# A change to a kernel

A Trainium2 kernel in Tile. Each change is traced through the code before it is run; then its result is given, and at the end why.

## The inputs

From the reference program:

~~~python
D_MODEL = 1024
BATCH = 1
SEQ = 1024
DEPTH = 2
GRID_W = 64
CTX_LEN = 256
HD = 64
D_A = D_MODEL // 2
D_B = D_MODEL - D_A
H_A = D_A // (2 * HD)
H_B = D_B // HD
QBLK = 128
WIN_R = 8
WIN_C = 16
ROPE_THETA = 10000.0
D_RNN = D_MODEL
N_RG_BLOCKS = 8
RG_BW = D_RNN // N_RG_BLOCKS
RG_C = 8.0
CONV_RNN = 4
D_FF = ((8 * D_MODEL // 3 + 127) // 128) * 128
CONV_FFN = 3
N_EVEN = (DEPTH + 1) // 2
N_ODD = DEPTH // 2
DEEPNORM_ALPHA = (2 * DEPTH) ** 0.25
DEEPNORM_BETA = (8 * DEPTH) ** -0.25
NORM_EPS = 1e-5
kernel_name = 'hybrid_diffattn_natten_rglru_dit'
_drawn_inputs = setup_inputs
def setup_inputs(seed: int = 0) -> dict:
    key = jax.random.key(seed)
    keys = list(jax.random.split(key, 40))
    f32 = jnp.float32
    def nrm(shape, scale):
        return jax.random.normal(keys.pop(), shape, f32) * scale
    u = jax.random.uniform(keys.pop(), (N_ODD, 2, D_RNN), f32, 0.81, 0.998)
    s = u ** (1.0 / RG_C)
    beta = DEEPNORM_BETA
    return {
        'x': nrm((BATCH, SEQ, D_MODEL), 1.0),
        'c': nrm((BATCH, D_MODEL), 1.0),
        'ctx': nrm((BATCH, CTX_LEN, D_MODEL), 1.0),
        'c_ctx': nrm((D_MODEL,), 1.0),
        'ada_w': nrm((DEPTH, D_MODEL, 6 * D_MODEL), 0.5 * D_MODEL ** -0.5),
        'ada_b': nrm((DEPTH, 6 * D_MODEL), 0.01),
        'ln1_g': 1.0 + nrm((DEPTH, D_MODEL), 0.02),
        'ln1_b': nrm((DEPTH, D_MODEL), 0.02),
        'ln2_g': 1.0 + nrm((DEPTH, D_MODEL), 0.02),
        'ln2_b': nrm((DEPTH, D_MODEL), 0.02),
        'ffn_w_up': nrm((DEPTH, D_MODEL, 2 * D_FF), D_MODEL ** -0.5),
        'ffn_conv_w': nrm((DEPTH, CONV_FFN, 2 * D_FF), CONV_FFN ** -0.5),
        'ffn_conv_b': nrm((DEPTH, 2 * D_FF), 0.01),
        'ffn_w_down': nrm((DEPTH, D_FF, D_MODEL), beta * D_FF ** -0.5),
        'att_w_in': nrm((N_EVEN, D_MODEL, 3 * (D_A + D_B)), D_MODEL ** -0.5),
        'att_w_out': nrm((N_EVEN, D_A + D_B, D_MODEL), beta * (D_A + D_B) ** -0.5),
        'diff_lq1': nrm((N_EVEN, HD), 0.1),
        'diff_lk1': nrm((N_EVEN, HD), 0.1),
        'diff_lq2': nrm((N_EVEN, HD), 0.1),
        'diff_lk2': nrm((N_EVEN, HD), 0.1),
        'diff_subln_g': 1.0 + nrm((N_EVEN, 2 * HD), 0.02),
        'na_rpb': nrm((N_EVEN, H_B, 2 * WIN_R - 1, 2 * WIN_C - 1), 0.02),
        'rnn_w_in': nrm((N_ODD, D_MODEL, 2 * D_RNN), D_MODEL ** -0.5),
        'rnn_conv_w': nrm((N_ODD, CONV_RNN, D_RNN), CONV_RNN ** -0.5),
        'rnn_conv_b': nrm((N_ODD, D_RNN), 0.01),
        'rg_a_param': jnp.log(s) - jnp.log1p(-s),
        'rg_wa': nrm((N_ODD, 2, N_RG_BLOCKS, RG_BW, RG_BW), RG_BW ** -0.5),
        'rg_ba': nrm((N_ODD, 2, N_RG_BLOCKS, RG_BW), 0.01),
        'rg_wx': nrm((N_ODD, 2, N_RG_BLOCKS, RG_BW, RG_BW), RG_BW ** -0.5),
        'rg_bx': nrm((N_ODD, 2, N_RG_BLOCKS, RG_BW), 0.01),
        'rnn_w_out': nrm((N_ODD, D_RNN, D_MODEL), beta * D_RNN ** -0.5),
    }
def setup_inputs(seed=0):
    import zlib
    import numpy as np
    out = dict(_drawn_inputs(seed))
    spreads = {}
    factors = {'ctx': 3.754,
     'ada_b': 5.01,
     'ffn_conv_b': 34.593,
     'diff_lq1': 8.0,
     'diff_lk1': 8.0,
     'diff_lq2': 8.0,
     'diff_lk2': 8.0,
     'diff_subln_g': 52.436,
     'na_rpb': 64.0,
     'rnn_conv_b': 8.0,
     'rg_ba': 64.0,
     'rg_bx': 64.0}
    for name, (base, spread) in spreads.items():
        noise = np.random.default_rng([zlib.crc32(name.encode()), seed]).standard_normal(out[name].shape)
        drawn = base * np.exp(spread * noise) if base else spread * noise
        out[name] = jnp.asarray(drawn.astype(out[name].dtype))
    for name, factor in factors.items():
        out[name] = (out[name] * factor).astype(out[name].dtype)
    return out
~~~

## The kernel

This version passes the check below. Parts that the changes do not touch are left out, as marked.

~~~python
import itertools
from functools import partial
from contextlib import ExitStack
import numpy as np
import concourse.bass as bass
import concourse.tile as tile
from concourse import mybir
F32 = mybir.dt.float32
F32R = mybir.dt.float32r
AF = mybir.ActivationFunctionType
ALU = mybir.AluOpType
AX = mybir.AxisListType
PSUM = bass.MemoryType.PSUM
DRAM = bass.MemoryType.DRAM
P = 128
D = 1024
KD = D // P
TL = 1024
TC = 256
T = TL + TC
NT = T // P
NTL = TL // P
GW = 64
DFF = 2816
KF = DFF // P
ALPHA = float(np.float32((2 * 2) ** 0.25))
EPS = 1e-5
LAM0 = 0.8 - 0.6
NEG = -1e30
CHUNKS = ((0, 512), (512, 512), (1024, 256))
LCHUNKS = CHUNKS[:2]
KEEP = 2
KEEP_LAST = 3
FINISH = "PPPPMMDD"
C_LN = 0
C_FC = C_LN + 64
C_RC = C_FC + 352
C_RG = C_RC + 40
C_END = C_RG + 48
class Kernel:
    def __init__(self, nc, tc, es, a):
# ... lines 42 to 47 left out
        self.ring = self.pool(es, "ring", 3)
        self.aring = None
        d = es.enter_context(tc.tile_pool(name="dram", bufs=1, space=DRAM))
        self.qk_s = [d.tile([P, T], F32, name=f"qk_s{i}", tag=f"qk_s{i}") for i in range(16)]
        self.v_s = d.tile([NT, P, D], F32, name="v_s", tag="v_s")
        self.att_s = d.tile([KD, P, T], F32, name="att_s", tag="att_s")
        self.g_s = d.tile([KF, P, T], F32, name="g_s", tag="g_s")
        self.x_s = [d.tile([NT, P, D], F32, name=f"x_s{i}", tag=f"x_s{i}") for i in range(3)]
        self.gate_s = d.tile([2, 2, KD, 2, P], F32, name="gate_s", tag="gate_s")
        self.r_s = d.tile([KD, P, TL], F32, name="r_s", tag="r_s")
    def pool(self, es, name, bufs, space=bass.MemoryType.SB, **kw):
        return es.enter_context(self.tc.tile_pool(name=name, bufs=bufs, space=space,
                                                  reuse_waits="tile", **kw))
    def ld(self, out, in_):
        i = self.nc.sync.dma_start(out=out, in_=in_)
        if self.ld_key:
            self.in_turn(self.ld_key, i)
    def st(self, out, in_):
        return self.nc.sync.dma_start(out=out, in_=in_)
    def in_turn(self, key, first, last=None):
        if key in self.turns:
            self.after(first, self.turns[key])
        self.turns[key] = last or first
    def after(self, ins, prev):
        self.tc.add_manual_dep(ins.ins, prev.ins.name, mybir.DependencyInfo(
            mybir.DependencyClass.NoSync, mybir.DependencyReason.DATA), reason="order")
    def split(self, raw, h, l, sub=None):
        self.cast = self.nc.scalar.copy(h, raw)
        (sub or self.nc.vector).tensor_sub(l, raw, h.bitcast(F32))
    def load_split(self, pool, src, shape, tag, rbufs, bufs, sub=None, cast=None):
        raw = pool.tile(shape, F32, name=tag + "r", tag=tag + "r", bufs=rbufs)
        h = pool.tile(shape, F32R, name=tag + "h", tag=tag + "q", bufs=bufs)
        l = pool.tile(shape, F32R, name=tag + "l", tag=tag + "q", bufs=bufs)
        self.ld(raw, src)
        if cast is None:
            self.split(raw, h, l, sub)
        else:
            cast.tensor_copy(h, raw)
            sub.tensor_sub(l, raw, h.bitcast(F32))
        return h, l
    def weight(self, src, shape=(P, KD, P), sub=None, cast=None):
        return self.load_split(self.ring, src, list(shape), "w", 3, 6, sub or self.nc.gpsimd, cast)
    def mm3(self, out, a, b, first=True, last=True, **kw):
        mm = self.nc.tensor.matmul
        i = mm(out, a[0], b[0], start=first, stop=False, **kw)
        mm(out, a[0], b[1], start=False, stop=False, **kw)
        j = mm(out, a[1], b[0], start=False, stop=last, **kw)
        if self.pe_key:
            self.in_turn(self.pe_key, i, j)
    def bcast_row(self, tile_, row):
        self.ld(tile_, row.to_broadcast([P, row.shape[-1]]))
    def setup(self):
        nc, c, a = self.nc, self.const, self.a
        craw = c.tile([P, KD, 2], F32, name="craw")
        self.ld(craw, a["cc"])
        cs = c.tile([P, KD, 2], F32, name="cs")
        nc.scalar.activation(cs, craw, AF.Silu)
        self.s4 = c.tile([P, KD, 4], F32R, name="s4")
        nc.scalar.copy(self.s4[:, :, 0:2], cs)
        nc.vector.tensor_sub(self.s4[:, :, 2:4], cs, self.s4[:, :, 0:2].bitcast(F32))
        self.sel = c.tile([5, 2], F32, name="sel")
        self.ld(self.sel, a["sel"])
        self.ident = c.tile([P, P], F32, name="ident")
        self.cv = c.tile([P, C_END], F32, name="cv")
        self.mhalf = c.tile([P, 1], F32, name="mhalf")
        nc.gpsimd.memset(self.mhalf, -0.5)
        self.modc = [c.tile([P, 6, KD, 2], F32, name=f"modc{l}") for l in range(2)]
        self.modA = [c.tile([P, KD, 2], F32, name=f"modA{i}") for i in range(3)]
        self.modB = [c.tile([P, KD, 2], F32, name=f"modB{i}") for i in range(3)]
    def setup2(self, tmp):
# ... lines 118 to 120 left out
        lq = tmp.tile([P, 4, 64], F32, name="lq")
        self.ld(lq, a["lqk"].unsqueeze(0).to_broadcast([P, 4, 64]))
        self.gv = c.tile([P, 1], F32, name="gv")
        self.ld(self.gv, a["subln"])
        nc.vector.tensor_scalar_mul(self.gv, self.gv, 1.0 - LAM0)
        lp = tmp.tile([P, 2, 64], F32, name="lp")
        ls = c.tile([P, 2], F32, name="ls")
        self.nlam = c.tile([P, 1], F32, name="nlam")
# ... lines 129 to 133 left out
    def lnv(self, l, which):
        return self.cv[:, C_LN + (l * 4 + which) * 8:C_LN + (l * 4 + which) * 8 + 8]
    def fold(self, i, l_ln, ln, l_mod, sh, sc, n=2):
        nc = self.nc
        g = self.lnv(l_ln, ln).unsqueeze(2).to_broadcast([P, KD, n])
        b = self.lnv(l_ln, ln + 1).unsqueeze(2).to_broadcast([P, KD, n])
        m = self.modc[l_mod]
        A, B = self.modA[i][:, :, :n], self.modB[i][:, :, :n]
        nc.vector.tensor_mul(A, m[:, sc, :, :n], g)
        nc.vector.tensor_mul(B, m[:, sc, :, :n], b)
        nc.vector.tensor_add(B, B, m[:, sh, :, :n])
    def ada(self, pool, jobs, b):
        nc = self.nc
        nr = max(2 if l == 0 or part < 2 else 1 for l, part in jobs)
        rows = pool.tile([P, nr, D], F32, name="c_rows")
        self.ld(rows, self.a["c_rows"][:nr].unsqueeze(0).to_broadcast([P, nr, D]))
        nc.scalar.activation(rows, rows, AF.Silu)
        bias = pool.tile([P, 2, 6, KD], F32, name="ada_b")
        self.ld(bias, self.a["ada_b"])
        for l, part in jobs:
            n = 2 if l == 0 or part < 2 else 1
            assert n <= nr
            sums = pool.tile([P, KD, 2], F32, name="sums", tag="sums", bufs=2)
            for k in range(KD):
                w = self.ring.tile([P, D], F32, name="wr", tag="wr")
# ... lines 159 to 168 left out
            if part in (2, 5):
                row = (pool.tile([KD, 2, P], F32, name="row", tag="row") if n == 2 else
                       self.ln.tile([P, 512], F32, name="m", tag="m", bufs=2)[:KD, :2 * P].rearrange(
# ... lines 172 to 178 left out
    def rows_to_channels(self, pool, ps, bias, dsts):
        nc = self.nc
        rows = pool.tile([5, 512], F32, name="ada_rows", tag="ada_rows", bufs=2)
# ... lines 182 to 196 left out
    def alloc_h(self, es, **kw):
        pool = self.pool(es, "h", 1, **kw)
        self.hh = pool.tile([P, KD, T], F32R, name="hh")
        self.hl = pool.tile([P, KD, T], F32R, name="hl")
    def alloc_q(self, es, ctx):
        pool = self.pool(es, "hq", 1, side="right")
        two = lambda name, w=(KD // 2, 512): tuple(pool.tile([P, *w], F32R, name=name + i) for i in "hl")
        self.q = {n: two(n) for n in ("b11", "b21", "b22")}
        self.hc = two("hc", (KD, TC)) if ctx else None
        self.es12 = ExitStack()
        p12 = self.pool(self.es12, "m12", 1, side="right")
        self.m12 = [p12.tile([P, 512], F32, name=f"m12{k}", tag=f"m12{k}") for k in range(KD // 2)]
    def modulate_q(self, ys, t0, fold):
# ... lines 210 to 212 left out
        A, B = self.modA[fold], self.modB[fold]
        for k in range(KD):
# ... lines 215 to 218 left out
            m = (self.m12[k][:, c0:c0 + n] if raw else
                 self.ln.tile([P, 512], F32, name="m", tag="m", bufs=2)[:, :n])
# ... lines 221 to 227 left out
    def sums(self, es):
# ... lines 229 to 233 left out
        tiles = {(n, k): pool.tile([P, 2, 512], F32R, name=n, tag=f"{n}{k}")
                 for n in ("t1", "t2", "t3", "t4") for k in K if n != "t4" or k < 2}
        pool_t = self.pool(es_t, "tq", 1)
        tmp = lambda: pool_t.tile([P, 512], F32, name="tq", tag="tq", bufs=2)
        def parts(n, k, t, sub):
            o = tiles[n, k]
            self.split(t, o[:, 0], o[:, 1], sub)
        def t2(k):
            t, (h, l) = tmp(), part("b11", k)
            nc.vector.tensor_add(t, self.m12[k], h)
            nc.vector.tensor_add(t, t, l)
            parts("t2", k, t, nc.vector)
            return t
        def t4(k, t):
            h, l = part("b21", k)
            nc.vector.tensor_sub(t, h, t)
            nc.vector.tensor_add(t, t, l)
            parts("t4", k, t, nc.gpsimd if k % 2 else nc.vector)
# ... lines 252 to 268 left out
        for k in (2, 3):
            tiles["t4", k] = pool.tile([P, 2, 512], F32R, name="t4", tag=f"t4{k}")
# ... lines 271 to 274 left out
    def block(self, out, w, c0, cn, more=()):
        more = iter(more)
        for k in range(KD):
            self.mm3(out, (w[0][:, k], w[1][:, k]),
                     (self.hh[:, k, c0:c0 + cn], self.hl[:, k, c0:c0 + cn]), k == 0, k == KD - 1)
            next(more, None)
    def qkv(self, esa):
        nc, a = self.nc, self.a
        with ExitStack() as es:
# ... lines 284 to 286 left out
            with ExitStack() as es1:
                vp = self.pool(es1, "vproj", 1)
                wv = []
                def w_v(half, k):
                    raw = self.ring.tile([P, 512], F32, name="wvr", tag="wr")
                    h = vp.tile([P, 512], F32R, name="wvh", tag=f"wvh{k}")
                    lo = vp.tile([P, 512], F32R, name="wvl", tag=f"wvl{k}")
                    self.ld(raw, a["w_v"][half, k])
                    self.split(raw, h, lo, nc.gpsimd)
                    wv.append((h, lo))
                def v_part(half, t, ps, ks):
                    sl = slice(t * P, (t + 1) * P)
                    for k in ks:
                        self.mm3(ps, (hh[:, k, sl], hl[:, k, sl]), wv[8 * half + k], k == 0,
                                 k == KD - 1)
                    if k == KD - 1:
                        v = vp.tile([P, 512], F32, name="v", tag="v", bufs=2)
                        nc.scalar.copy(v, ps)
                        self.st(self.v_s[t, :, half * 512:half * 512 + 512], v)
                self.ld_key, self.pe_key = "start", "start_pe"
                for q in range(4):
                    rows = self.banks(7)
                    for c in range(4):
                        raw = self.sets[0].tile([P, 2, 512], F32, name="ada_raw",
                                                tag=("kh0", "kh1", "kl0", "kl1", "v")[(4 * q + c) % 5])
                        w = [self.ring.tile([P, 2, 512], F32R, name="w" + i, tag="wq", bufs=6)
# ... lines 313 to 331 left out
                    for k in (2 * q, 2 * q + 1):
                        xr = self.sets[0].tile([P, T], F32, name="x_raw",
# ... lines 334 to 358 left out
            with ExitStack() as es1:
                qp = self.pool(es1, "qkproj", 1)
                more = self.ada(qp, [(0, p) for p in (2, 3, 4, 5)] + [(1, 0), (1, 1)], 0)
                cos = qp.tile([P, TL], F32, name="cos")
                sin = qp.tile([P, TL], F32, name="sin")
# ... lines 364 to 368 left out
                for n, i in enumerate((0, 4, 1, 5, 2, 6, 3, 7, 8, 12, 9, 13, 10, 14, 11, 15)):
# ... lines 370 to 379 left out
                    q = qp.tile([P, T], F32, name="q", tag="q")
# ... lines 381 to 387 left out
                    if i < 8:
                        rot = qp.tile([P, TL], F32, name="rot", tag="rot")
# ... lines 390 to 398 left out
    def heads(self, n, out, sub=None):
# ... lines 400 to 403 left out
        v = pool.tile([P, NT, P], F32, name="v", tag="v")
        out.append((parts, v))
        for m in range(2):
            rows = slice(m * 64, m * 64 + 64)
            qr = pool.tile([P, T], F32, name="qr", tag="qr")
            kr = pool.tile([P, T], F32, name="kr", tag="kr")
# ... lines 410 to 412 left out
            qs = pool.tile([P, T], F32R, name="qs", tag=f"qs{m}")
            kh = pool.tile([P, T], F32R, name="kh", tag=f"kh{m}")
            kl = pool.tile([P, T], F32R, name="kl", tag=f"kl{m}")
            parts.append((qs, kh, kl))
            yield
            self.dve(nc.vector.tensor_copy(qs, qr))
            self.pl(nc.gpsimd.tensor_sub(qs[64:128], qr[64:128], qs[64:128].bitcast(F32)))
            yield
            self.dve(nc.vector.tensor_copy(kh, kr))
            if sub is None:
                self.pl(nc.gpsimd.tensor_sub(kl, kr, kh.bitcast(F32)))
            else:
                sub.tensor_sub(kl, kr, kh.bitcast(F32))
        self.ld(v, self.v_s[:, :, n * P:(n + 1) * P].rearrange("t p e -> p t e"))
    def dve(self, ins):
        self.in_turn("att_dve", ins)
    def pl(self, ins):
        self.in_turn("att_pool", ins)
    def act(self, *args, **kw):
        self.in_turn("att_act", self.nc.scalar.activation(*args, **kw))
    def mm(self, *args, **kw):
        self.in_turn("att_pe", self.nc.tensor.matmul(*args, **kw))
    def turn(self, out, in_):
        self.in_turn("att_pe", self.nc.tensor.transpose(out, in_, self.ident))
    def room(self):
        self.rooms = self.rooms % 4 + 1
        i = self.rooms - 1
        return (self.pool_p if i < 2 else self.pool_a).tile([P, T], F32, name="p", tag=f"p{i % 2}")
    def scores(self, out, parts, tq, k0, n):
        qs, kh, kl = parts
        q = qs[:, tq:tq + P]
        self.mm(out, q, kh[:, k0:k0 + n], start=True, stop=False)
        self.mm(out, q, kl[:, k0:k0 + n], start=False, stop=True)
    def attention(self):
        with ExitStack() as es:
            self.pool_a = self.pool(es, "att", 1)
            d = self.diff
            n = NatAttention(self, d.heads)
            units = [(d, h, b) for h in range(4) for b in range(NTL + 1)]
            nd = len(units)
            units += [(n, h, j, m) for h in range(4) for j in range(NTL + 1) for m in range(2)
                      if j < NTL or m == 0]
            steps = [self.first] + [o.unit(*u) for o, *u in units[1:]]
            due = []
            def s(i, n=1):
                if 0 <= i < len(units):
                    for _ in range(n):
                        next(steps[i], None)
            def done(i):
                if 0 <= i < nd and units[i][2] == NTL:
                    due.append((i + (3 if i < nd - 1 else 6), units[i][0].finish(units[i][1])))
            def f(i, n=1):
                if due and due[0][0] <= i:
                    for _ in range(n):
                        if next(due[0][1], 0) == 0:
                            due.pop(0)
                            break
            for i in range(nd):
# ... lines 471 to 481 left out
                d.ahead(h, b)
                if h == 2 and b > 2 or h == 3 and b < 2:
                    next(n.first, None)
                s(0 if last else i + 1)
                s(i)
                s(i - 1)
                done(i - 1)
            for i in range(nd, len(units) + 2):
                s(i + 2)
                if i == nd:
# ... lines 492 to 494 left out
                if t >= nd:
                    s(t, 2)
                    f(i, 2)
                if i < len(units):
                    n.ahead(*units[i][1:])
                if i == nd:
                    s(nd - 1, 2)
                    done(nd - 1)
                elif t > nd:
                    s(t - 1, 2)
    def turn_out(self, o, blk, scale, bank):
        st = self.pool_a.tile([P, T], F32, name="st", tag="st", bufs=1)
        for g0 in range(0, NT, 4):
            gn = min(4, NT - g0)
            ot = self.banks(next(bank), w=gn * P)
            for i in range(gn):
                self.turn(ot[:, i * P:(i + 1) * P], o[:, g0 + i])
            yield
            self.act(st[:, g0 * P:(g0 + gn) * P], ot, AF.Copy, scale=scale)
            if g0 + 4 >= NT:
                self.st(self.att_s[blk], st)
            yield
    def gates(self, pool, l, which, n):
        out = []
        for s in range(n):
            g = pool.tile([P, D], F32, name=f"g{s}")
            src = self.gate_s[l, which, :, s].unsqueeze(0)
            self.ld(g.rearrange("p (k c) -> p k c", k=KD), src.to_broadcast([P, KD, P]))
            out.append(g)
        return out
    def ln_vecs(self, pool, l, which):
        out = []
        for i in range(2):
            t_ = pool.tile([P, D], F32, name=f"lnv{i}")
            self.bcast_row(t_, self.a["lnv"][l * 4 + which * 2 + i:l * 4 + which * 2 + i + 1])
            out.append(t_)
        return out
    def ln_tile(self, pool, y, x, last):
        nc = self.nc
        s4 = pool.tile([P, 4], F32, name="s4", tag="s4", bufs=4)
# ... lines 535 to 539 left out
        nc.gpsimd.tensor_tensor(rs, rs, self.mhalf, op=ALU.pow)
        if not last:
            nc.vector.tensor_mul(nm, nm, rs)
            nc.scalar.activation(y, y, AF.Identity, scale=rs, bias=nm)
        return nm, rs
    def modulate(self, ys, t0, fold):
        nc = self.nc
        s = 0 if t0 < NTL else 1
        n = len(ys) * P
        A, B = self.modA[fold], self.modB[fold]
        sl = slice(t0 * P, t0 * P + n)
        for k in range(KD):
            pt = self.bank()
            for i, y in enumerate(ys):
                nc.tensor.transpose(pt[:, i * P:(i + 1) * P], y[:, k * P:(k + 1) * P], self.ident)
            m = self.ln.tile([P, 512], F32, name="m", tag="m", bufs=2)
            nc.scalar.activation(m[:, :n], pt[:, :n], AF.Identity, scale=A[:, k, s:s + 1],
                                 bias=B[:, k, s:s + 1])
            nc.vector.tensor_copy(self.hh[:, k, sl], m[:, :n])
            nc.vector.tensor_sub(self.hl[:, k, sl], m[:, :n], self.hh[:, k, sl].bitcast(F32))
            yield
    def spare(self, which):
        which = itertools.cycle(which)
        self.bank = lambda: self.banks(next(which))
    def banks(self, i, n=1, w=None):
        return self.pb[:, i * 512:i * 512 + (w or n * 512)]
    def proj_ln(self, src, w, nk, l, which, nt, x_in, x_out, nx, fold, sizes, more=(), held={},
# ... lines 567 to 569 left out
        with ExitStack() as es:
# ... lines 571 to 576 left out
            for size in sizes:
# ... lines 578 to 586 left out
                for k in range(nk):
# ... lines 588 to 600 left out
                    else:
                        hl = (self.sets[0].tile([P, T], F32R, name="a", tag=("qs0", "kh0", "kl0")[k % 3])
                              if first else
                              self.aring.tile([P, T], F32R, name="a", tag=f"a{next(self.aslot)}"))
# ... lines 605 to 607 left out
                    else:
                        ar = (self.sets[0].tile([P, 512], F32, name="ar", tag=("qr", "kr", "v")[k % 3])
                              if first else
                              self.aring.tile([P, 512], F32, name="ar", tag="ar", bufs=3))
# ... lines 612 to 640 left out
                def norm(t):
                    x = pool.tile([P, D], F32, name="x", tag="x", bufs=3)
                    self.ld(x, x_in[t])
                    sums[t] = self.ln_tile(pool, ys[t], x, last(t))
                def rows(t):
# ... lines 646 to 665 left out
                    xn = pool.tile([P, D], F32, name="xn", tag="xn", bufs=2)
# ... lines 667 to 669 left out
                for (t, half), o in zip(group, acc):
                    hs = slice(half * 512, half * 512 + 512)
                    if half == 0:
                        ys[t] = self.ln.tile([P, T], F32, name="y", tag=f"y{t % 5}")[:, :D]
# ... lines 674 to 701 left out
            def rest():
                for f in late:
                    f()
                es_rows.close()
# ... lines 706 to 709 left out
    def chain(self, left):
        while left:
            for _ in left[0]:
                yield
            left.pop(0)
    def conv(self, c, u, cvw):
        nc, n = self.nc, u.shape[-1]
        nc.scalar.activation(c, u, AF.Identity, scale=cvw[:, 1:2], bias=cvw[:, 3:4])
        nc.vector.scalar_tensor_tensor(c[:, 1:], u[:, :n - 1], cvw[:, 0:1], c[:, 1:],
                                       op0=ALU.mult, op1=ALU.add)
        nc.vector.scalar_tensor_tensor(c[:, :n - 1], u[:, 1:], cvw[:, 2:3], c[:, :n - 1],
                                       op0=ALU.mult, op1=ALU.add)
    def quarters(self, j, l, order):
        nc, half = self.nc, KD // 2
        have = {}
        def load(part):
            r = self.ring.tile([P, KD, P], F32, name="wr", tag="wr")
            self.ld(r, self.a["w_up"][l, part * KF + j])
            have[f"a{part + 1}1"], have[f"a{part + 1}2"] = r[:, :half], r[:, half:]
# ... lines 729 to 732 left out
        def parts(x, sub):
            i = next(self.wslot)
            w = (self.ring.tile([P, 2, half, P], F32R, name="wq", tag="wq", bufs=6) if i < 6 else
                 self.aring.tile([P, T], F32R, name="aq", tag=f"a{i - 6}")[:, :D].rearrange(
                     "p (i k c) -> p i k c", i=2, k=half))
            self.split(x, w[:, 0], w[:, 1], sub)
            return w
        def tmp():
            return self.aring.tile([P, 512], F32, name="sq", tag="ar", bufs=3).rearrange(
                "p (k c) -> p k c", k=half)
# ... lines 743 to 745 left out
        def get(n):
            if n not in have and n[0] == "a":
                load(1)
            if n not in have:
                x, y, op = made[n]
                x, y = get(x), get(y)
                have[n] = tmp()
                op(have[n], x, y)
            return have[n]
        for n in order:
            yield n, parts(get(n), dve if n[0] == "a" else pl)
    SEVEN = {"p1": ("a11", "b11"), "p2": ("a12", "b21"), "p6": ("s2", "t2"), "p5": ("s1", "t1"),
             "p7": ("s3", "t3"), "p3": ("s4", "b22"), "p4": ("a22", "t4")}
    AHEAD = 4
    def ffn_up(self, l, nt, left, rows, lanes, jobs=()):
# ... lines 761 to 767 left out
        seq = early + [(j, "p3") for j in soon] + [(j, i) for j in range(2) for i in cg]
# ... lines 769 to 774 left out
        with ExitStack() as es:
# ... lines 776 to 794 left out
            def lane(i):
                return self.ln.tile([P, T], F32, name="lane", tag=f"y{lanes[i]}")
            def copy(ps):
                t_ = self.ln.tile([P, 512], F32, name="m", tag="m", bufs=2)
                nc.scalar.copy(t_, ps)
                return t_
            def chan(j, part):
                at = C_FC + (l * 44 + part * KF + j) * 4
                return self.cv[:, at:at + 4]
            def gate(j):
                if not ctx or j < 2:
                    c[j, 0] = lane(3)
                if ctx and j < 2:
                    self.conv(c[j, 0][:, TL:], self.banks(6 + j % 2)[:, :TC], chan(j, 0))
                self.conv(c[j, 0][:, :TL], u[j, 0][:, :TL], chan(j, 0))
                nc.scalar.activation(c[j, 0][:, :n], c[j, 0][:, :n], AF.Gelu_apprx_tanh)
            def finish(j, i):
                A, B, C = (self.banks(3 * (j % 2) + b) for b in range(3))
                X = self.banks(6 + j % 2)
                if i == "p1":
                    small[j, 1] = copy(A)
                elif i == "p2":
                    u[j, 0] = lane(j % 2)
                    nc.vector.tensor_add(u[j, 0][:, :512], B, small.pop((j, 1)))
                elif i == "cg":
                    if j > 1:
                        c[j, 0] = lane(3)
                        self.conv(c[j, 0][:, TL:], X[:, :TC], chan(j, 0))
                elif i == "p6":
                    small[j, 2] = copy(A)
                    if j in soon:
                        t_ = small.pop((j, 2))
                        nc.vector.tensor_add(t_, B, t_)
                        nc.vector.tensor_add(u[j, 0][:, 512:TL], C, t_)
                        gate(j)
                elif i == "p5":
                    small[j, 5] = copy(B if j in soon else C)
                elif i == "p7":
                    u[j, 1] = lane(2)
                    nc.vector.tensor_add(u[j, 1][:, 512:TL], A, small.pop((j, 5)))
                elif i == "p3":
                    if j not in soon:
                        nc.vector.tensor_add(u[j, 0][:, 512:TL], C, small.pop((j, 2)))
                        gate(j)
                elif i == "p4":
                    nc.scalar.copy(u[j, 1][:, :512], A)
                    c[j, 1] = lane(4)
                    self.conv(c[j, 1][:, :TL], u[j, 1][:, :TL], chan(j, 1))
                elif i == "cv":
                    self.conv(c[j, 1][:, TL:], X[:, TC:], chan(j, 1))
                if i == end:
                    g = u.pop((j, 0))
                    nc.vector.tensor_mul(g[:, :n], c.pop((j, 0))[:, :n], c.pop((j, 1))[:, :n])
                    u.pop((j, 1))
                    self.st(self.g_s[j, :, :n], g[:, :n])
                    del made[j], making[j]
            for at, (j, i) in enumerate(seq):
                for jj, ii in seq[at:at + self.AHEAD]:
                    make(jj, wants(ii))
                A, B, C = (self.banks(3 * (j % 2) + b) for b in range(3))
                X = self.banks(6 + j % 2)
# ... lines 856 to 889 left out
    def rnn(self, left):
# ... lines 891 to 895 left out
        t16 = lambda n: pool.tile([P, 16], F32, name=n)
# ... lines 897 to 913 left out
        big = lambda tag, bufs=1, w=T, dt=F32: pool.tile([P, w], dt, name=tag, tag=tag, bufs=bufs)
        px, py, pg = self.banks(0, w=T), self.banks(3, w=TL), self.banks(5, w=T)
        act = nc.scalar.activation
        def turn(*args, **kw):
            self.in_turn("rnn", act(*args, **kw))
        def lane(i, n):
            j = {0: 0, 1: 1, 4: 2}.get(i)
            if j is not None and n % 2:
                return self.aring.tile([P, T], F32, name="lane", tag=f"a{j}")
            return self.ln.tile([P, T], F32, name="lane", tag=f"y{i}")
        def dve(ins):
            self.in_turn("rnn_dve", ins)
        def gelu(n):
            yg = lane(4, n)[:, :TL]
            turn(yg, py, AF.Gelu_apprx_tanh)
            return yg
# ... lines 930 to 977 left out
        def between(more, half, end):
            for k in range(KD):
                if k == KD // 2 - 1 and half or k == KD - 1 and end:
                    next(more)
                yield
        more = iter(())
        held = {}
        self.pe_key = "rnn_pe"
        for n in range(KD):
# ... lines 987 to 1019 left out
            raw = self.aring.tile([P, 512], F32, name="ar", tag="ar", bufs=3)
            g = [pool.tile([P, 4, P], F32R, name=f"wg{i}", tag=f"wg{i}") for i in range(2)]
# ... lines 1022 to 1025 left out
        def rest():
            with es:
                yield from more
        return rest(), held
    def run(self):
# ... lines 1031 to 1033 left out
        self.pb = self.pool(esa, "banks", 1, PSUM).tile([P, 8 * 512], F32, name="pb")
# ... lines 1035 to 1047 left out
        def begun():
            es0.close()
            self.alloc_q(esh, True)
        left, rest = self.proj_ln(self.att_s, a["w_ao"], KD, 0, 0, NT, a["x"], self.x_s[0], NT, 0, (5, 5, 5, 5),
                            begun=begun, early=True, quarters=True)
        self.ffn_up(0, NT, left, rest, (0, 1, 2, 3, 4), [(1, p) for p in range(2, 6)])
# ... lines 1054 to 1060 left out
        more, held = self.rnn(left)
        def begun():
            es1.close()
            self.alloc_q(esh, False)
# ... lines 1065 to 1070 left out
class DiffAttention:
    def __init__(self, kn):
        self.kn = kn
        self.heads, self.outs = [], {}
        for _ in kn.heads(0, self.heads, kn.nc.vector):
            pass
        self.next = iter(())
    def ahead(self, h, b):
        kn = self.kn
        if b == 1:
            self.next = kn.heads(h + 1, self.heads)
            next(self.next)
        elif 1 < b < NTL:
            next(self.next, None)
    def unit(self, h, b):
        kn, nc = self.kn, self.kn.nc
        parts, v = self.heads[h]
        nt, n, nk, k0 = (1, T, NT, 0) if b < NTL else (2, TC, 2, NTL)
        small = lambda name, w: kn.pool_p.tile([P, w], F32, name=name, tag=name, bufs=4)
        nm, ss, rr, cf = small("nm", 4), small("ss", 4), small("rr", 4), small("cf", 2)
# ... lines 1091 to 1103 left out
        for m in range(2):
            p.append(kn.room()[:, :n * nt])
            for t in range(nt):
                j, sl = m * nt + t, slice(t * n, (t + 1) * n)
                kn.act(p[m][:, sl], ps[m][:, sl], AF.Exp, bias=nm[:, j:j + 1],
                       accum_out=ss[:, j:j + 1])
            if m == 1:
                kn.dve(nc.vector.reciprocal(rr[:, :2 * nt], ss[:, :2 * nt]))
                kn.dve(nc.vector.scalar_tensor_tensor(
                    cf[:, :nt], ss[:, :nt], kn.nlam, rr[:, nt:2 * nt], op0=ALU.mult, op1=ALU.mult))
            yield
        for c0, c1 in ((0, 512), (512, T)) if b < NTL else ((0, TC), (TC, 2 * TC)):
            t = c0 // n
            kn.dve(nc.vector.scalar_tensor_tensor(p[0][:, c0:c1], p[1][:, c0:c1], cf[:, t:t + 1],
                                                  p[0][:, c0:c1], op0=ALU.mult, op1=ALU.add))
            yield
        pool = kn.pool_a
        wT = pool.tile([P, T], F32, name="wT", tag="wT", bufs=2)
        def turn(g):
            pt = kn.banks((6, 7, 6)[g])
            w = min(4, nt * nk - 4 * g)
            for j in range(w):
                kn.turn(pt[:, j * P:(j + 1) * P], p[0][:, (4 * g + j) * P:(4 * g + j + 1) * P])
            return wT[:, 4 * g * P:(4 * g + w) * P], pt[:, :w * P]
        kn.act(*turn(0), AF.Copy)
        yield
        if b < NTL:
            for g in [turn(1), turn(2)]:
                kn.act(*g, AF.Copy)
        yield
        if b == 0:
            self.outs[h] = pool.tile([P, NT, P], F32, name="o", tag="o", bufs=2)
        o = self.outs[h]
        rs = pool.tile([P, 2], F32, name="rs", tag="rs", bufs=2)
        po = [kn.banks(7)[:, t * P:(t + 1) * P] for t in range(nt)]
        for t in range(nt):
            for j in range(nk):
                kn.mm(po[t], wT[:, (t * nk + j) * P:(t * nk + j + 1) * P], v[:, k0 + j],
                      start=j == 0, stop=j == nk - 1)
        for t in range(nt):
            kn.dve(nc.vector.tensor_scalar_mul(o[:, b + t], po[t], rr[:, t:t + 1]))
        yield
        for t in range(nt):
            sq = pool.tile([P, P], F32, name="sq", tag="sq", bufs=2)
            kn.act(sq, o[:, b + t], AF.Square, accum_out=rs[:, t:t + 1])
        pl, r = nc.gpsimd, rs[:, :nt]
        kn.pl(pl.tensor_scalar(r, r, 1.0 / P, EPS, op0=ALU.mult, op1=ALU.add))
        kn.pl(pl.tensor_tensor(r, r, kn.mhalf.to_broadcast([P, nt]), op=ALU.pow))
        for t in range(nt):
            kn.pl(pl.tensor_scalar_mul(o[:, b + t], o[:, b + t], rs[:, t:t + 1]))
    def finish(self, h):
        return self.kn.turn_out(self.outs[h], h, self.kn.gv, itertools.repeat(6))
class NatAttention:
    plan = "hthhtttthht"
    def __init__(self, kn, heads):
        self.kn, self.pool = kn, kn.pool_a
        self.cm = self.pool.tile([P, GW], F32, name="cm")
        kn.ld(self.cm, kn.a["colmask"])
        self.heads, self.bias, self.outs = heads, {}, {}
        self.slot, self.pair = 0, 4
        self.first = self.tables(0)
    def tables(self, pr):
        nc = self.kn.nc
        bt, bi = self.bias[pr] = [], []
        for m in range(2):
            b_ = self.pool.tile([P, 15, GW], F32, name="bt", tag=f"bt{m}", bufs=2)
            self.kn.ld(b_, self.kn.a["rpb"][2 * pr + m])
            bt.append(b_)
            yield
            pl = self.kn.pl
            pl(nc.gpsimd.tensor_add(b_, b_, self.cm.unsqueeze(1).to_broadcast([P, 15, GW])))
            yield
            i_ = self.pool.tile([P, 9, GW], F32, name="bi", tag=f"bi{m}", bufs=2)
            bi.append(i_)
            pl(nc.gpsimd.tensor_copy(i_, b_[:, 3:12]))
            pl(nc.gpsimd.tensor_scalar_add(i_[0:64, 8], i_[0:64, 8], NEG))
            pl(nc.gpsimd.tensor_scalar_add(i_[64:128, 0], i_[64:128, 0], NEG))
            yield
    def ahead(self, pr, j, m):
        if pr < 3 and (j, m) == (1, 0):
            self.next = {"h": self.kn.heads(5 + pr, self.heads), "t": self.tables(pr + 1)}
        i = 2 * j + m - 2
        if pr < 3 and 0 <= i < len(self.plan):
            next(self.next[self.plan[i]], None)
    @staticmethod
    def window(j):
        return (2 * j - 4, 9, 192) if 2 <= j <= 5 else (0 if j < 2 else 8, 8, 0)
    def unit(self, pr, j, m):
        kn, nc, pool = self.kn, self.kn.nc, self.pool
        parts, v = self.heads[4 + pr]
        bt, bi = self.bias[pr]
        ps = kn.banks(self.slot, 2)
        self.slot = 2 - self.slot
        nu = 4 if j == NTL else 1
        nm, ss, rr = (kn.pool_p.tile([P, 4], F32, name=s, tag=s, bufs=4)[:, :nu] for s in ("nm", "ss", "rr"))
        r0, nr, c0 = self.window(j)
        if j < NTL:
            cut = 512 - c0
            kn.scores(ps[:, c0:512], parts[m], j * P, r0 * GW, cut)
            if nr == 9:
                kn.scores(ps[:, 512:768], parts[m], j * P, r0 * GW + cut, 256)
            c1 = c0 + nr * GW
            kn.scores(ps[:, c1:c1 + TC], parts[m], j * P, TL, TC)
            b_ = bi[m] if nr == 9 else bt[m][:, r0 - 2 * j + 7:r0 - 2 * j + 7 + nr]
            mx = kn.pool_p.tile([P, 2], F32, name="mx", tag="mx", bufs=4)
            kn.dve(nc.vector.tensor_reduce(mx[:, 0:1], ps[:, c1:c1 + TC], axis=AX.X, op=ALU.max))
            kn.dve(nc.vector.tensor_tensor_reduce(
                ps[:, c0:c1], ps[:, c0:c1], b_.rearrange("p a c -> p (a c)"), 1.0, mx[:, 0:1],
                ALU.add, ALU.max, mx[:, 1:2]))
            kn.dve(nc.vector.tensor_scalar_mul(nm, mx[:, 1:2], -1.0))
            ps = ps[:, c0:c1 + TC]
        else:
            for u in range(4):
                kn.scores(ps[:, u * TC:(u + 1) * TC], parts[u % 2], TL + u // 2 * P, TL, TC)
            kn.dve(nc.vector.tensor_reduce(nm, ps.rearrange("p (u k) -> p u k", u=nu), axis=AX.X,
                                           op=ALU.max, negate=True))
        n = ps.shape[1]
        yield
        p = kn.room()
        for u in range(nu):
            sl = slice(u * n // nu, (u + 1) * n // nu)
            kn.act(p[:, sl], ps[:, sl], AF.Exp, bias=nm[:, u:u + 1], accum_out=ss[:, u:u + 1])
        kn.dve(nc.vector.reciprocal(rr, ss))
        for u in range(nu):
            sl = slice(u * n // nu, (u + 1) * n // nu)
            kn.dve(nc.vector.tensor_scalar_mul(p[:, sl], p[:, sl], rr[:, u:u + 1]))
        yield
        pT = pool.tile([P, T], F32, name="wT", tag="wT", bufs=2)
        self.pair = 10 - self.pair
        ba, bb = kn.banks(self.pair), kn.banks(self.pair + 1)
        work = ((ba, 0, 4, 0), (bb, 4, 4 if j == NTL else 2, 4 * P if j == NTL else nr * GW))
        for pt, g0, gn, c0 in work:
            for g in range(gn):
                kn.turn(pt[:, g * P:(g + 1) * P], p[:, c0 + g * P:c0 + (g + 1) * P])
        if j < NTL and nr == 9:
            kn.turn(bb[:64, 2 * P:3 * P], p[:, 8 * GW:9 * GW])
        yield
        for pt, g0, gn, c0 in work:
            kn.act(pT[:, g0 * P:(g0 + gn) * P], pt[:, :gn * P], AF.Copy)
        if j < NTL and nr == 9:
            kn.dve(nc.vector.tensor_copy(pT[:64, 6 * P:7 * P], bb[:64, 2 * P:3 * P]))
        yield
        if pr not in self.outs:
            self.outs[pr] = pool.tile([P, T], F32, name="o", tag="o", bufs=2)
        o = self.outs[pr]
        if j == NTL:
            for u in range(4):
                hs, qs = slice(u % 2 * 64, u % 2 * 64 + 64), slice(u // 2 * P, u // 2 * P + P)
                for k in range(2):
                    kn.mm(ba[hs, qs], v[:, NTL + k, hs], pT[:, (2 * u + k) * P:(2 * u + k + 1) * P],
                          start=k == 0, stop=k == 1)
            yield
            kn.act(o[:, TL:], ba[:, :TC], AF.Copy)
            kn.st(kn.att_s[4 + pr], o)
            return
        seq = [(k, P, r0 // 2 + k) for k in range(4)] + [(4 + k, P, NTL + k) for k in range(2)]
        if nr == 9:
            seq.append((6, 64, r0 // 2 + 4))
        hs = slice(m * 64, m * 64 + 64)
        po = bb[hs, 3 * P:]
        for k, (s, n, tb) in enumerate(seq):
            kn.mm(po, v[:n, tb, hs], pT[:n, s * P:(s + 1) * P], start=k == 0, stop=k == len(seq) - 1)
        yield
        kn.act(o[hs, j * P:(j + 1) * P], po, AF.Copy)
def _blocks(w, n):
    k, c = w.shape
    return np.ascontiguousarray(w.reshape(k // P, P, c // n, n).transpose(2, 1, 0, 3))
def _chan(v):
    v = v.reshape(-1, v.shape[-1] // P, P)
    return v.reshape(-1, P).T
def _layout(inp):
# ... lines 1275 to 1277 left out
    x = np.concatenate([lat, ctx], 0)
    o["x"] = np.ascontiguousarray(x.reshape(NT, P, D))
    o["xT"] = np.ascontiguousarray(x.T.reshape(KD, P, T).transpose(1, 0, 2))
    cc = np.stack([f["c"][0], f["c_ctx"]], -1)
# ... lines 1282 to 1314 left out
    o["subln"] = np.ascontiguousarray(f["diff_subln_g"].reshape(P, 1))
    cq, ck = np.arange(GW)[:, None], np.arange(GW)[None]
    rel = np.clip(ck - cq + 15, 0, 30)
    low = f["na_rpb"][0][:, :, rel].transpose(0, 2, 1, 3)
    up = low[:, :, np.maximum(np.arange(15) - 1, 0)]
    o["rpb"] = np.ascontiguousarray(np.concatenate([low, up], 1))
    c0 = np.clip(np.arange(GW) - 8, 0, GW - 16)[:, None]
    cm = np.where((ck >= c0) & (ck < c0 + 16), 0.0, NEG).astype(np.float32)
    o["colmask"] = np.ascontiguousarray(np.concatenate([cm, cm], 0))
# ... lines 1324 to 1334 left out
    o["cos"] = np.ascontiguousarray(np.tile(np.cos(ang), (2, 1)))
    o["sin"] = np.ascontiguousarray(np.tile(np.sin(ang) * sign, (2, 1)))
    return o
def kernel(**inputs):
# ... lines 1339 to 1343 left out
    a = {n: nc.dram_tensor(n, v.shape, mybir.dt.from_np(v.dtype), kind="ExternalInput").ap()
         for n, v in arrays.items()}
    out = nc.dram_tensor("out", (NTL, P, D), F32, kind="ExternalOutput").ap()
# ... lines 1347 to 1353 left out
~~~

## The check

Each version is built for the chip and then run in the instruction-level simulator with its race detector on. The run must end, and the outputs must be finite and agree with the reference within bounds. A version can fail by a data race, a semaphore race, a deadlock, NaN or inf, wrong values, a read of memory that it has not written, or a refusal by the build. The simulator fills memory that was never written with NaN and refuses most reads of bytes that still belong to an earlier tile. Tile gives a tile its slot at its first write; tiles of one tag take their slots in the order in which the code first writes them, while other ready work may be reordered; a deadlock over slots is found when the kernel is built.

## Change 1, to the kernel above

~~~diff
--- before.py
+++ after.py
@@ -502,6 +502,7 @@
                     done(nd - 1)
                 elif t > nd:
                     s(t - 1, 2)
+            n.finish()
     def turn_out(self, o, blk, scale, bank):
         st = self.pool_a.tile([P, T], F32, name="st", tag="st", bufs=1)
         for g0 in range(0, NT, 4):
@@ -1161,6 +1162,7 @@
         kn.ld(self.cm, kn.a["colmask"])
         self.heads, self.bias, self.outs = heads, {}, {}
         self.slot, self.pair = 0, 4
+        self.due, self.unit_no, self.st = [], 0, None
         self.first = self.tables(0)
     def tables(self, pr):
         nc = self.kn.nc
@@ -1224,9 +1226,6 @@
             sl = slice(u * n // nu, (u + 1) * n // nu)
             kn.act(p[:, sl], ps[:, sl], AF.Exp, bias=nm[:, u:u + 1], accum_out=ss[:, u:u + 1])
         kn.dve(nc.vector.reciprocal(rr, ss))
-        for u in range(nu):
-            sl = slice(u * n // nu, (u + 1) * n // nu)
-            kn.dve(nc.vector.tensor_scalar_mul(p[:, sl], p[:, sl], rr[:, u:u + 1]))
         yield
         pT = pool.tile([P, T], F32, name="wT", tag="wT", bufs=2)
         self.pair = 10 - self.pair
@@ -1237,34 +1236,57 @@
                 kn.turn(pt[:, g * P:(g + 1) * P], p[:, c0 + g * P:c0 + (g + 1) * P])
         if j < NTL and nr == 9:
             kn.turn(bb[:64, 2 * P:3 * P], p[:, 8 * GW:9 * GW])
+        out = self.turned(bb, self.unit_no) if j < NTL else None
+        self.unit_no += 1
         yield
         for pt, g0, gn, c0 in work:
             kn.act(pT[:, g0 * P:(g0 + gn) * P], pt[:, :gn * P], AF.Copy)
+        if out:
+            out()
         if j < NTL and nr == 9:
             kn.dve(nc.vector.tensor_copy(pT[:64, 6 * P:7 * P], bb[:64, 2 * P:3 * P]))
         yield
         if pr not in self.outs:
-            self.outs[pr] = pool.tile([P, T], F32, name="o", tag="o", bufs=2)
+            self.outs[pr] = pool.tile([P, NT, P], F32, name="o", tag="o", bufs=2)
         o = self.outs[pr]
         if j == NTL:
             for u in range(4):
-                hs, qs = slice(u % 2 * 64, u % 2 * 64 + 64), slice(u // 2 * P, u // 2 * P + P)
                 for k in range(2):
-                    kn.mm(ba[hs, qs], v[:, NTL + k, hs], pT[:, (2 * u + k) * P:(2 * u + k + 1) * P],
-                          start=k == 0, stop=k == 1)
+                    kn.mm(ba[:, u * GW:(u + 1) * GW], pT[:, (2 * u + k) * P:(2 * u + k + 1) * P],
+                          v[:, NTL + k, u % 2 * GW:(u % 2 + 1) * GW], start=k == 0, stop=k == 1)
             yield
-            kn.act(o[:, TL:], ba[:, :TC], AF.Copy)
-            kn.st(kn.att_s[4 + pr], o)
+            for u in range(4):
+                kn.act(o[:, NTL + u // 2, u % 2 * GW:(u % 2 + 1) * GW], ba[:, u * GW:(u + 1) * GW],
+                       AF.Copy, scale=rr[:, u:u + 1])
+            self.due += [(self.unit_no, pr, t) for t in range(NTL, NT)]
             return
         seq = [(k, P, r0 // 2 + k) for k in range(4)] + [(4 + k, P, NTL + k) for k in range(2)]
         if nr == 9:
             seq.append((6, 64, r0 // 2 + 4))
-        hs = slice(m * 64, m * 64 + 64)
-        po = bb[hs, 3 * P:]
+        hs = slice(m * GW, m * GW + GW)
+        po = ba[:, :GW]
         for k, (s, n, tb) in enumerate(seq):
-            kn.mm(po, v[:n, tb, hs], pT[:n, s * P:(s + 1) * P], start=k == 0, stop=k == len(seq) - 1)
+            kn.mm(po, pT[:n, s * P:(s + 1) * P], v[:n, tb, hs], start=k == 0, stop=k == len(seq) - 1)
         yield
-        kn.act(o[hs, j * P:(j + 1) * P], po, AF.Copy)
+        kn.act(o[:, j, hs], po, AF.Copy, scale=rr)
+        if m == 1:
+            self.due.append((self.unit_no, pr, j))
+    def turned(self, bank, now):
+        if not self.due or self.due[0][0] > now:
+            return None
+        kn, (_, pr, t) = self.kn, self.due.pop(0)
+        kn.turn(bank[:, 3 * P:], self.outs[pr][:, t])
+        if t == 0:
+            self.st = self.pool.tile([P, T], F32, name="st", tag="st", bufs=1)
+        def move():
+            kn.act(self.st[:, t * P:(t + 1) * P], bank[:, 3 * P:], AF.Copy)
+            if t == NT - 1:
+                kn.st(kn.att_s[4 + pr], self.st)
+        return move
+    def finish(self):
+        bank = itertools.cycle((6, 7))
+        while self.due:
+            self.turned(self.kn.banks(next(bank)), self.unit_no)()
 def _blocks(w, n):
     k, c = w.shape
     return np.ascontiguousarray(w.reshape(k // P, P, c // n, n).transpose(2, 1, 0, 3))
~~~

### Trace

1. Hunks in order.
 - `attention`: `n.finish()` is added after the second loop, inside the `ExitStack`.
 - `NatAttention.__init__`: `self.due`, `self.unit_no` and `self.st` are added.
 - `unit`, step 2: the multiplication of `p` by `rr` is removed; `rr` is now read later.
 - `unit`, step 3: `self.turned(bb, self.unit_no)` may transpose one block into `bb[:, 3*P:]`; step 4 calls the returned `move`.
 - `o` changes from `[P, T]` to `[P, NT, P]`, tag "o", bufs=2.
 - The j == NTL branch: outputs are query-major in `ba[:, u*64:...]`, scaled by `rr[:, u]`, and two entries go to `due`.
 - The j < NTL branch: `po = ba[:, :GW]`, matmul operands swapped, `scale=rr`.
 - `turned` and `finish` are new; `turned` makes a tile with tag "st", bufs=1, in `self.pool`.

2. Are the new matmuls legal and correct? `kn.mm(po, pT[:n, ...], v[:n, tb, hs])` gives pT.T @ v: K=n, 128 output rows (queries), 64 columns (channels of head m), in one bank. With n=64 both operands start at partition 0. In the NTL branch u=3 writes columns 192:256, with query block u//2=1 and channels 64:128; `o[:, 9, 64:128]` receives it. The indices agree with the old `hs, qs`.

3. Is the deferred scale equivalent? `p` rows are queries and `rr` is a per-query sum's reciprocal. The output rows are queries too, so `scale=rr` ([P,1] for j < NTL, a column for NTL) multiplies each row after the linear product. The Trainium skill's ScalarE page allows a per-partition pointer as scale. Equivalent.

4. Does `rr` live long enough? Its tag has bufs=4. It is written in a unit's step 2 and last read in step 6. Under the loop placement worked out in step 8, that is three loop iterations later, so about three are live, and at most four. No shortage appears.

5. Does the new PSUM use collide? `bb[:, 384:512]` is free: `bb` holds columns 0:256, plus 256:384 when nr == 9. The previous `po` in those columns is gone. `po` in `ba[:, :64]` overwrites columns that step 4's `kn.act(pT..., pt...)` has read; Tile's tracking supplies that wait. The first matmul's `start` clears the bits of bank `ba`, where no other group is open. Closed.

6. Space: `[P, 10, 128]` F32 is 5120 bytes per partition, as `[P, 1280]` was; "st" is also 5120 bytes and the tag exists in `pool_a` already, from `turn_out`. No growth.

7. Does tag "o" with two slots hold? `DiffAttention.outs` shares it. Nat 0's `o` takes head 2's slot, Nat 1's takes head 3's, and Nat 2's needs Nat 0's, whose last blocks are transposed in the first few units of pr 1, while pr 2's first write comes after 17 units. That alone does not block.

8. Who else uses tag "st"? `turn_out` writes `st = self.pool_a.tile(... name="st", tag="st", bufs=1)`, and `self.pool` is `kn.pool_a`. It is the same single slot. Diff head 3's `finish` is delayed into the Nat loop: `due.append((i + (3 if i < nd - 1 else 6), ...))` with i = nd-1 gives nd+5. So does Nat's first "st" write fall between or before the `turn_out` writes?

 The definition of `t` is left out (lines 492 to 494). It is bounded by what is printed: `s(t - 1, 2)` must complete unit len-1, and the last i is len+1, so t is no later than i-1. The guard `if t >= nd` beside `if i == nd: s(nd - 1, 2)` fits t = i-1. Unit steps: 1 scores, 2 exp, 3 transposes, 4 copies, 5 matmuls, 6 final copy; `s(t, 2)` runs 3 and 4, `s(t-1, 2)` runs 5 and 6.

9. First trips with t = i-1.
 - i=nd+1: unit nd steps 3, 4; `due` empty, `unit_no`=1.
 - i=nd+2: unit nd+1 steps 3, 4; `unit_no`=2; unit nd steps 5, 6 with m=0, nothing appended.
 - i=nd+3: unit nd+2 steps 3, 4; `unit_no`=3; unit nd+1 ends with m=1, so (3, 0, 0) is appended.
 - i=nd+4: unit nd+3 step 3 calls `turned(bb, 3)`. `self.due[0][0] > now` is 3 > 3, false. t == 0 makes Nat's "st" tile, and step 4's `move` writes `st[:, 0:128]`. That is the first write, so it takes the one slot. `f(nd+4)` does nothing, as nd+5 > nd+4.
 - i=nd+5: unit nd+4's `turned` finds `due` empty, since block 1's entry comes only when unit nd+3 ends. Then `f(i, 2)` runs head 3's `turn_out` twice: transposes, then `self.act(st[:, 0:512], ...)` on a second "st" tile. After that unit nd+3 ends and appends (5, 0, 1).
 - i=nd+6: `turned(bb, 5)` transposes block 1; its `move` writes Nat's "st" again.

10. Can the second tile get its slot? Nat's tile is released only after all its accessors: the moves of t=0 to 9 and `kn.st(kn.att_s[4 + pr], self.st)` at t=9. Every move uses `kn.act`, and so does `turn_out`; `act` is `self.in_turn("att_act", ...)`, whose `after` adds an ordering edge from each activation to the next in code order. The diff copy at nd+5 therefore precedes Nat's move of block 1. The diff copy waits for the slot, the slot waits for Nat's store, the store waits for the later moves, and those moves wait behind the diff copy. This is a cycle.

11. Could a different hidden `t` escape it? A smaller lag (t = i) brings Nat's first write earlier still. Even i-2 would place it in `s(t, 2)` at nd+5, ahead of `f(i, 2)` on the next line. `f` cannot start head 3's finish before nd+5. No printed line separates the two tiles.

12. Middle and last trips, had it run: pr 1's t=0 comes after pr 0's t=9, since `due` is first in, first out, so Nat's own "st" tiles are sequential. At the end `unit_no`=68 and no key exceeds it, so `turned(...)` in `finish` never returns None.

13. Weighing: the arithmetic, operands and banks close. The fault is the single-slot tag "st", held by Nat's ten-part gathering while head 3's `turn_out` asks for it in the middle of an ordered activation chain. It does not depend on the schedule, because the edges fix the order. A deadlock over slots should be found when the kernel is built, before any value is computed. The remaining doubt is the unseen `t` line.

Verdict before the run: it deadlocks (chance of passing: 6 in 100).

### Result

The version deadlocked.

~~~text
DeadlockException: Deadlock detected!
Tile bt_5635 (needed by I-5636, InstDMACopy from kernel.py::62) is waiting for a slot of tag 'bt0' of pool 'att' (bufs=2); all of that tag's slots are held by bt_4007, bt_4994.
Tile bt_5832 (needed by I-5833, InstDMACopy from kernel.py::62) is waiting for a slot of tag 'bt1' of pool 'att' (bufs=2); all of that tag's slots are held by bt_4194, bt_5206.
Tile wh_7436 (needed by I-7439, InstTensorCopy from kernel.py::75) is waiting for a slot of tag 'wq' of pool 'ring' (bufs=6); all of that tag's slots are held by wh_7358, wh_7384, wh_7410, wl_7359, wl_7385, wl_7411.
Tile wr_7513 (needed by I-7516, InstDMACopy from kernel.py::62) is waiting for a slot of tag 'wr' (without tag= or offset=, a tile's tag is its name) of pool 'ring' (bufs=3); all of that tag's slots are held by wr_7435, wr_7461, wr_7487.
Tile v_5589 (needed by I-5942, InstDMACopy from kernel.py::62) is waiting for a slot of tag 'v' (without tag= or offset=, a tile's tag is its name) of pool 'set0' (bufs=1); all of that tag's slots are held by v_4418.
Tile qr_5710 (needed by I-5712, InstDMACopy from kernel.py::62) is waiting for a slot of tag 'qr' (without tag= or offset=, a tile's tag is its name) of pool 'set0' (bufs=1); all of that tag's slots are held by qr_5590.
Tile kr_5711 (needed by I-5714, InstDMACopy from kernel.py::62) is waiting for a slot of tag 'kr' (without tag= or offset=, a tile's tag is its name) of pool 'set0' (bufs=1); all of that tag's slots are held by kr_5591.
Tile v_6215 (needed by I-6568, InstDMACopy from kernel.py::62) is waiting for a slot of tag 'v' (without tag= or offset=, a tile's tag is its name) of pool 'set1' (bufs=1); all of that tag's slots are held by v_4951.
Tile st_5067 (needed by I-5072, InstActivation from kernel.py::432) is waiting for a slot of tag 'st' (without tag= or offset=, a tile's tag is its name) of pool 'att' (bufs=1); all of that tag's slots are held by st_5027.
[cut]
~~~

## Trying a fix

Step 10 found it: `st_5067`, needed by I-5072, the activation after four transposes in `turn_out`, waits for `st_5027`, Nat's tile, in pool 'att' with bufs=1. The message is cut. A repair must start Nat's gathering after head 3's store, without another slot.

~~~diff
--- before.py
+++ after.py
@@ -1273,5 +1273,5 @@
             self.due.append((self.unit_no, pr, j))
     def turned(self, bank, now):
-        if not self.due or self.due[0][0] > now:
+        if now < 8 or not self.due or self.due[0][0] > now:
             return None
         kn, (_, pr, t) = self.kn, self.due.pop(0)
~~~

`f(i, 2)` runs the three groups of `turn_out` at nd+5, nd+6 and nd+7. With t = i-1, `now` reaches 8 at nd+9; even t = i gives nd+8. The tiles then follow one another and no space is added. Three blocks may queue, but one drains per unit and two units make one block. Pair 2's "o" comes much later, and `finish` passes 68. The left-out lines and errors hidden behind the deadlock remain the risk. Chance of passing: 87 in 100.

The patched version passed the check.

The run confirms that the later start removes the cycle and that nothing behind it fails; the patched version was not run on a chip. The patch cures the fault. It drops no turn of Nat's. It delays the first ones to a fixed count, picked by hand to fall after the `turn_out` that the key nd+5 starts. "One drains per unit" is not exact: the unit with `j == NTL` calls no `turned`, which still leaves 16 calls for the ten blocks of a pair. By the trace's t = i-1, a reading of left-out lines, `now < 7` would do. "A repair must" is too strong: a slot or tag of Nat's own, untested, would also break the cycle, if space allows.

## Why change 1 failed

The deciding rule comes from the code (`bufs=1` in both places, the `att_act` chain) and from the stated slot rule: a second tile of the tag waits until every use of the first is over, and the chain lets no later activation pass the one that waits. In the kernel before the change, Nat wrote `o` to `att_s` directly and opened no `st`, so `turn_out` was the tag's only printed user.

On a chip. The build stops while the instructions are being ordered, so no program exists and nothing reaches a chip.

The trace in hindsight. The forecast of a deadlock was right, and step 10 decided it. Step 9's counts hold on recount: key (3, 0, 0) added at nd+3, Nat's `st` opened at nd+4, `turn_out` at nd+5, `turned(bb, 5)` at nd+6. The 68 Nat units of step 12 also hold (4 times 17).

The placement t = i-1 rested on left-out lines, bounded in step 8 by the last trip; the message's pair agrees with the resulting order. That bound says that the lag is at most one, so that t is at least i-1. Step 8's "no later than i-1" is wrong if it is read as a limit on the value of t. Step 11's i-2 lies outside the bound, and t = i is the case inside it. Step 4's "about three are live" also leaned on unseen placement of the exp step. The patched version's pass settles that `rr`, the swapped matmuls, the deferred scale and the two `o` slots were no obstacle to the check.

To carry over. When a change opens a tile of an existing `bufs=1` tag and fills it over many units, list every other user of that tag in the same pool. Check whether one can be first written in between, and whether an edge or a chain makes a remaining use of the first tile wait for that write. The same check applies to a tag with more slots once all of them are held.
